# A change to a kernel

A Trainium2 kernel in raw Bass. Each change is traced through the code before it is run; then its result is given, and at the end why.

## The inputs

From the reference program:

~~~python
D_MODEL = 1024
BATCH = 1
SEQ = 1024
DEPTH = 1
PLE_DIM = 256
EPS = 1e-6
HG_HEADS = 4
HG_DK = 128
HG_DV = 128
HG_WIDTH = HG_HEADS * HG_DK
HG_CHUNK = 64
RET_HEADS = 4
RET_DK = 128
RET_DV = 256
RET_QK_WIDTH = RET_HEADS * RET_DK
RET_V_WIDTH = RET_HEADS * RET_DV
RET_CHUNK = 128
ROPE_BASE = 10000.0
IN_SPLITS = [HG_WIDTH, HG_WIDTH, HG_WIDTH, HG_WIDTH,
             RET_QK_WIDTH, RET_QK_WIDTH, RET_V_WIDTH, RET_V_WIDTH,
             D_MODEL, D_MODEL]
IN_TOTAL = sum(IN_SPLITS)
N_GROUPS = 4
EXPERTS_PER_GROUP = 8
N_EXPERTS = N_GROUPS * EXPERTS_PER_GROUP
TOP_K_IN_GROUP = 2
D_EXPERT = 256
kernel_name = 'hybrid_hgrn2_retention_hmoe_block'
_drawn_inputs = setup_inputs
def setup_inputs(seed: int = 0) -> dict:
    key = jax.random.key(seed)
    ks = jax.random.split(key, 24)
    f32 = jnp.float32
    def nrm(k, shape, fan):
        return jax.random.normal(k, shape, f32) * (fan ** -0.5)
    def gain(k, shape):
        return 1.0 + 0.02 * jax.random.normal(k, shape, f32)
    return {
        'x': jax.random.normal(ks[0], (BATCH, SEQ, D_MODEL), f32),
        'p': jax.random.normal(ks[1], (DEPTH, BATCH, SEQ, PLE_DIM), f32),
        'mix_norm': gain(ks[2], (DEPTH, D_MODEL)),
        'w_in': nrm(ks[3], (DEPTH, D_MODEL, IN_TOTAL), D_MODEL),
        'hg_lb_logits': 0.5 * jax.random.normal(ks[4], (DEPTH + 1, HG_WIDTH), f32),
        'hg_norm': gain(ks[5], (DEPTH, HG_DV)),
        'ret_norm': gain(ks[6], (DEPTH, RET_DV)),
        'w_branch_a': nrm(ks[7], (DEPTH, HG_WIDTH, D_MODEL), HG_WIDTH),
        'w_branch_b': nrm(ks[8], (DEPTH, RET_V_WIDTH, D_MODEL), RET_V_WIDTH),
        'w_out': nrm(ks[9], (DEPTH, D_MODEL, D_MODEL), D_MODEL),
        'ffn_norm': gain(ks[10], (DEPTH, D_MODEL)),
        'w_router_group': nrm(ks[11], (DEPTH, D_MODEL, N_GROUPS), D_MODEL),
        'b_router_group': 0.01 * jax.random.normal(ks[12], (DEPTH, N_GROUPS), f32),
        'w_router_expert': nrm(ks[13], (DEPTH, D_MODEL, N_EXPERTS), D_MODEL),
        'b_router_expert': 0.01 * jax.random.normal(ks[14], (DEPTH, N_EXPERTS), f32),
        'w_expert_gate': nrm(ks[15], (DEPTH, N_EXPERTS, D_MODEL, D_EXPERT), D_MODEL),
        'w_expert_up': nrm(ks[16], (DEPTH, N_EXPERTS, D_MODEL, D_EXPERT), D_MODEL),
        'w_expert_down': nrm(ks[17], (DEPTH, N_EXPERTS, D_EXPERT, D_MODEL), D_EXPERT),
        'ple_norm': gain(ks[18], (DEPTH, D_MODEL)),
        'w_ple_gate': nrm(ks[19], (DEPTH, D_MODEL, D_MODEL), D_MODEL),
        'w_ple_proj': nrm(ks[20], (DEPTH, PLE_DIM, D_MODEL), PLE_DIM),
        'final_norm': gain(ks[21], (D_MODEL,)),
    }
def setup_inputs(seed=0):
    import zlib
    import numpy as np
    out = dict(_drawn_inputs(seed))
    spreads = {}
    factors = {'hg_norm': 10.97,
     'ret_norm': 11.892,
     'b_router_group': 6.343,
     'b_router_expert': 14.468,
     'ple_norm': 64.0,
     'final_norm': 7.563,
     'ffn_norm': 3.167}
    for name, (base, spread) in spreads.items():
        noise = np.random.default_rng([zlib.crc32(name.encode()), seed]).standard_normal(out[name].shape)
        drawn = base * np.exp(spread * noise) if base else spread * noise
        out[name] = __import__('jax').numpy.asarray(drawn.astype(out[name].dtype))
    for name, factor in factors.items():
        out[name] = (out[name] * factor).astype(out[name].dtype)
    return out
~~~

## The kernel

This version passes the check below. Parts that the changes do not touch are left out, as marked.

~~~python
from contextlib import ExitStack
import numpy as np
import concourse.bass as bass
import concourse.mybir as mybir
F32 = mybir.dt.float32
F32R = mybir.dt.float32r
F16 = mybir.dt.float16
I32 = mybir.dt.int32
ALU = mybir.AluOpType
ACT = mybir.ActivationFunctionType
AX = mybir.AxisListType
P = 128
S = 1024
D = 1024
KT = D // P
TT = S // P
HALF = 512
# ... lines 18 to 35 left out
PLE = 256
# ... lines 37 to 43 left out
XS, YS = 4, 2
FAR = 1 << 20
# ... lines 46 to 56 stand in the diff
    def __init__(self, eng, sem, base=0):
        self.eng, self.sem, self.base, self.n = eng, sem, base, 0
# ... lines 59 to 62 left out
    def wait(self, n=None):
# ... lines 64 to 74 left out
def at(i, n):
    return isinstance(i, int) and i == n
def first(i):
    return at(i, 0)
def bc(ap, dim, n):
    a = ap.unsqueeze(dim)
    shape = list(a.shape)
    shape[dim] = n
    return a.to_broadcast(shape)
class Memory:
    sems = []
    @classmethod
    def recycle(cls, nc):
        nc.clear_and_free_semaphores(cls.sems)
        nc.all_engine_barrier()
        cls.sems.clear()
    def __init__(self, nc, stage):
        self.nc, self.stage, self.ctx = nc, stage, ExitStack()
# ... lines 93 to 96 left out
    def sb(self, name, shape, dt=F32):
        return self.ctx.enter_context(self.nc.sbuf_tensor(f"{self.stage}_{name}", shape, dt))
    def ps(self, name, shape):
        return self.ctx.enter_context(self.nc.psum_tensor(f"{self.stage}_{name}", shape, F32))
    def sem(self, name):
        self.sems.append(self.nc.alloc_semaphore(f"{self.stage}_{name}"))
        return self.sems[-1]
    def block(self):
        return self.ctx.enter_context(self.nc.Block())
def three_passes(nc, out, parts):
    n = len(parts)
    for k, (sh, sl, mh, ml) in enumerate(parts):
        nc.tensor.matmul(out, sh, mh, start=(k == 0), stop=False)
        nc.tensor.matmul(out, sh, ml, start=False, stop=False)
        mm = nc.tensor.matmul(out, sl, mh, start=False, stop=(k == n - 1))
    return mm
class Ring:
    def __init__(self, nc, m, kt, w, used, per=1, name="w", slots=None, asked=None, split=None):
        self.nc = nc
        self.raw, self.hi, self.lo = slots or Ring.slots(m, kt, w, name)
# ... lines 117 to 121 left out
    def slots(m, kt, w, name, raw=None):
# ... lines 123 to 128 left out
    def load(self, sp, i, u, src, kt=KT):
        if first(i) and self.asked:
            return
        if not first(i):
            sp.wait_ge(self.lo_ok, 2 * i - 1 + u)
        sp.dma_start(self.raw[:, u, 0:kt], src).then_inc(self.loaded[u], 16)
    def split_hi(self, act, i, u, kt=KT):
        act.wait_ge(self.loaded[u], 16 * i + 16)
        if not first(i):
            act.wait_ge(self.used, self.per * (2 * i - 1 + u))
        self.nc.scalar.copy(self.hi[:, u, 0:kt], self.raw[:, u, 0:kt]).then_inc(self.hi_ok, 1)
    def split_lo(self, dve, i, u, kt=KT):
        dve.wait_ge(self.hi_ok, 2 * i + u + 1)
        self.nc.vector.tensor_tensor(self.lo[:, u, 0:kt], self.raw[:, u, 0:kt],
                                     self.hi[:, u, 0:kt].bitcast(F32), ALU.subtract).then_inc(self.lo_ok, 1)
def normalised_values(nc, dram, kept):
# ... lines 145 to 150 left out
    with Memory(nc, "vals") as m:
        values, hT_hi, hT_lo, ident = kept["values"], kept["hT_hi"], kept["hT_lo"], kept["ident"]
        ring_raw, ring_hi, ring_lo = kept["weight_slots"]
        raw = nc.alloc_sbuf_tensor_at("vals_xT_raw", [P, KT, S], F32, offset=kept["hT_lo_at"])
# ... lines 155 to 163 left out
        x_in = [m.sem(f"x_in{t}") for t in range(TT)]
# ... lines 165 to 203 left out
        def _(sp):
# ... lines 205 to 255 left out
        def _(act):
# ... lines 257 to 338 left out
        def _(dve):
# ... lines 340 to 456 left out
        def _(pe):
# ... lines 458 to 487 left out
            def products(b, t):
# ... lines 489 to 504 left out
    cols = {"hgrn": (HF, HQ), "reten": (RQ + P, RK + P), "gate": (HGATE + 2 * P, HGATE + 3 * P)}[stage]
# ... lines 506 to 508 left out
    for half in halves:
        cols = slice(half * HALF, (half + 1) * HALF)
# ... lines 511 to 515 left out
def hgrn_heads(nc, dram, kept):
# ... lines 517 to 519 left out
    with Memory(nc, "hgrn") as m:
        raw, swapped, copied, swap_ok = kept["raw"], kept["swapped"], kept["copied"], kept["swap_ok"]
# ... lines 522 to 567 left out
        def _(sp):
# ... lines 569 to 579 left out
        def _(act):
# ... lines 581 to 634 left out
        def _(dve):
# ... lines 636 to 721 left out
        def _(pe):
# ... lines 723 to 744 left out
            def pair(i, n):
                if n == 0:
                    pe.wait_ge(k_ok, i + 1)
                    pe.wait_ge(q_ok, i + 1)
                    if i:
                        pe.wait_ge(masked, PAIRED * i)
                elif n == 1:
                    pe.wait_ge(q_scaled, i + 1)
                else:
                    pe.wait_ge(up, UP * i + 2 * n - 2)
                    pe.wait_ge(masked, PAIRED * i + n - 1)
                rhs = Q[:, i % 2] if n else q[:]
                for c in range(HG_NC):
                    r = HG_CHUNK * (c % 2)
                    mm = nc.tensor.matmul(pairs[r:r + HG_CHUNK, n % 2, c // 2, :], chunk(K[:, i % 2], c), chunk(rhs, c),
                                          start=True, stop=True)
                mm.then_inc(paired, 1)
# ... lines 762 to 802 left out
            for i in range(HG_HEADS):
                early = 1 if i == 0 else 0
# ... lines 805 to 832 left out
def retention_heads(nc, dram, kept):
    NC = TT
    with Memory(nc, "reten") as m:
# ... lines 836 to 838 left out
        raw, swapped, copied, swap_ok = kept["raw"], kept["swapped"], kept["copied"], kept["swap_ok"]
# ... lines 840 to 899 left out
        def _(sp):
# ... lines 901 to 925 left out
        def _(act):
# ... lines 927 to 980 left out
        def _(dve):
# ... lines 982 to 1098 left out
        def _(pe):
# ... lines 1100 to 1107 left out
            def head(i):
# ... lines 1109 to 1119 left out
                def pair(half):
                    if half or i:
                        pe.wait_ge(scored, 2 * i + half)
                    for j in range(4):
                        c = 4 * half + j
                        mm = nc.tensor.matmul(pairs[:, j, :], chunk(rot[:, 1, :], c), chunk(rot[:, 0, :], c),
                                              start=True, stop=True)
                    mm.then_inc(paired, 1)
# ... lines 1128 to 1173 left out
def gate_heads(nc, dram, kept):
# ... lines 1175 to 1179 left out
    with Memory(nc, "gate") as m:
# ... lines 1181 to 1183 left out
        board = Board(nc, kept["start"])
# ... lines 1185 to 1233 left out
        def bank(i):
# ... lines 1235 to 1243 left out
        def _(sp):
# ... lines 1245 to 1250 left out
            def load(p):
                for u, col in enumerate(couple_cols(p)):
                    if p:
                        sp.wait_ge(w_lo_ok, PARTS * (p - 1) + 6 + u)
                    else:
                        sp.wait_ge(ring.lo_ok, PLAIN - 3 + u)
                    sp.dma_start(ring.raw[:, u], w_in[:, :, col:col + P]).then_inc(loaded[u], 16)
# ... lines 1258 to 1275 left out
        def _(act):
# ... lines 1277 to 1281 left out
            def gate(t):
# ... lines 1283 to 1363 left out
        def _(dve):
# ... lines 1365 to 1483 left out
        def _(pe):
# ... lines 1485 to 1522 left out
class Board:
    def __init__(self, nc, start):
        self.nc, self.start = nc, start
    def at(self, name, kib, shape, dt=F32):
        return self.nc.alloc_sbuf_tensor_at(f"two_{name}", shape, dt, offset=self.start + int(kib * 1024))
    def pair(self, name, kib, shape):
        return self.at(name + "_raw", kib, shape), self.at(name + "_lo", kib, shape, F32R)
class ExpertRing:
# ... lines 1531 to 1556 left out
    def load(self, sp, dram, n):
        if n >= SLOTS:
            sp.wait_ge(self.used, n - SLOTS + 1)
        c = self.chunk_at(n)
        sp.dma_start(self.raw(n)[:], dram["w_e"][c * P:(c + 1) * P, :]).then_inc(self.landed[n % SLOTS], 16)
    def wait_landed(self, eng, n):
        eng.wait_ge(self.landed[n % SLOTS], 16 * (n // SLOTS) + 16)
    def split_hi(self, act, n):
        self.wait_landed(act, n)
        if n >= HI_SLOTS:
            act.wait_ge(self.used, n - HI_SLOTS + 1)
        self.nc.scalar.copy(self.high(n)[:], self.raw(n)[:]).then_inc(self.hi_ok, 1)
# ... lines 1569 to 1572 left out
def second_part(nc, dram, kept, out):
# ... lines 1574 to 1577 left out
    KP = PLE // P
    last = KT - 1
    with Memory(nc, "two") as m:
        board = Board(nc, kept["start"])
        ident = kept["ident"]
        m.sb("room", [P, int(ROOM * 256)])
        banks = m.ps("banks", [P, 8, HALF])
# ... lines 1585 to 1598 left out
        wo_parts = [(0, slice(0, KQ2)), (0, slice(KQ2, KT)), (HALF, slice(0, KT))]
# ... lines 1600 to 1604 left out
        wo_in, wo_later = [m.sem(f"wo_in{n}") for n in range(3)], m.sem("wo_later")
        x_in = [m.sem(f"x_in{t}") for t in range(TT)]
        m_hi_ok, m_lo_ok, last_hi_ok, last_lo_ok = (m.sem(n) for n in ("m_hi_ok", "m_lo_ok", "last_hi_ok", "last_lo_ok"))
        wo_hi_ok, wo_lo_ok = m.sem("wo_hi_ok"), m.sem("wo_lo_ok")
        out_full, evicted = m.sem("out_full"), m.sem("evicted")
        earlier_r, ones_r = (board.at(f"{name}_r", kib, [P, P], F16) for name, kib in (("earlier", 206.5625), ("ones", 146.3125)))
# ... lines 1611 to 1618 left out
        either, since = board.at("either", 145.8125, [P, T, E], F16), board.at("since", 146.8125, [P, T - 1, E], F16)
# ... lines 1620 to 1647 left out
        turned_ok, copied = ([m.sem(f"{n}{part}") for part in range(2)] for n in ("turned_ok", "copied"))
# ... lines 1649 to 1653 left out
        chunks = ExpertRing(nc, m, board)
# ... lines 1655 to 1677 left out
        over_at = {n: board.at(n, 205.8125 + i / 16, [P, 2, T]) for i, n in enumerate(names)}
# ... lines 1679 to 1682 left out
        f_hi = [board.at(f"f_hi{n}", kib, [P, 2, D], F32R) for n, kib in
                enumerate((8, RAW_AT[91 % SLOTS], RAW_AT[92 % SLOTS], HI_AT[0], HI_AT[1], HI_AT[2]))]
        f_raw, f_lo = zip(*((chunks.raw(CHUNKS + n)[:].rearrange("p (k d) -> p k d", k=2),
                             chunks.low(CHUNKS + n)[:].rearrange("p (k d) -> p k d", k=2)) for n in range(FINALS)))
        r = board.at("r", 16, [P, 2, 2, D])
        t_hi = board.at("t_hi", RAW_AT[93 % SLOTS], [P, 2, KT, P], F32R)
        t_lo = board.at("t_lo", RAW_AT[94 % SLOTS], [P, 2, KT, P], F32R)
        res = board.at("res", RAW_AT[95 % SLOTS], [P, 2, D])
        gate = board.at("gate", 0, [P, D])
# ... lines 1692 to 1697 stand in the diff
        summed3, mean3, rooted3, rstd3 = (m.sem(n) for n in ("summed3", "mean3", "rooted3", "rstd3"))
        gate_mm, proj_mm, gate_ok, mixed = (m.sem(n) for n in ("gate_mm", "proj_mm", "gate_ok", "mixed"))
# ... lines 1700 to 1706 stand in the diff
            return 2 * t + 3
        def proj_bank(t):
# ... lines 1709 to 1714 stand in the diff
            return (4 + t) % 8
        def merge_bank(c, n):
            return (4 if c % 2 == 0 else 0) + 2 * n
        def products(c, n, half):
# ... lines 1719 to 1728 left out
        def further(eng, n, before, body, after=None):
# ... lines 1730 to 1738 left out
        def _(dve):
            V = nc.vector
            def y_split(k):
                dve.wait_ge(y_hi_ok, k + 1)
                V.tensor_tensor(y_block(y_lo, k), y_block(y_raw, k), y_hi[:, k, :].bitcast(F32).rearrange(
                    "p (a b) -> p a b", b=P), ALU.subtract).then_inc(y_lo_ok, 1)
            def w_split(c, n):
                dve.wait_ge(w_hi_ok, 2 * c + n + 1)
                V.tensor_tensor(part_of(w_lo, c, n), part_of(w_raw, c, n), part_of(w_hi, c, n).bitcast(F32),
                                ALU.subtract).then_inc(w_lo_ok, 1)
            def gated_by(c, n, half=None):
                part = sig[:, n] if half is None else sig[:, n, half * HALF:(half + 1) * HALF]
                bank = merge_bank(c, n)
                sums = banks_at(bank, 2) if half is None else banks[:, bank + half, :]
                dve.wait_ge(multiplied, products(c, n, 1 if half is None else half))
# ... lines 1754 to 1856 left out
            def place_rows(a, b):
                n = b - a
                link(V.reduce_sum(rank[:, :, a:b], prod[:, :, 0:n], AX.X))
                link(V.tensor_tensor(onehot[:, :, a:b], bc(rank[:, :, a:b], 3, P),
                                     bc(bc(iota[:], 1, n), 1, 2), ALU.is_equal))
                marks["onehot", a] = steps.n
            wo_split(1, slice(0, 2), 2)
            wo_split(1, slice(2, KQ2), 3)
# ... lines 1865 to 1867 left out
            V.tensor_tensor(w_r[:], w_r[:], bc(gain_col[:], 2, R), ALU.mult).then_inc(gained_r, 1)
            dve.wait_ge(consts, 16 * 4)
            link(V.tensor_copy(earlier_r[:], earlier[:]))
            link(V.tensor_copy(ones_r[:], ones[:]))
            for q in range(4, 8):
                evict(q)
                if q == 4:
# ... lines 1875 to 1880 stand in the diff
                    dve.wait_ge(rows_out[t % 2], 16 * (t // 2))
                dve.wait_ge(evicted, 8 + t + 1 if half else t + 1)
                V.tensor_tensor(rows[:, t % 2, cols], x2[:, t, cols], gain_row[:, cols], ALU.mult).then_inc(row_gained, 1)
            for t in range(TT - 1):
                evict(8 + t)
# ... lines 1886 to 1891 stand in the diff
                if t == 5:
# ... lines 1893 to 1922 left out
            def x_lo(e):
                dve.wait_ge(xT_hi_ok, e + 1)
                V.tensor_tensor(xT_lo[e % 2][:].rearrange("p k t -> p (k t)"), banks_at(0, 2),
                                xT_hi[e % 2][:].bitcast(F32).rearrange("p k t -> p (k t)"), ALU.subtract).then_inc(xT_lo_ok, 1)
            def first_x_lo():
                for half, (ready, done) in enumerate(((first_hi, first_lo), (xT_hi_ok, xT_lo_ok))):
                    dve.wait_ge(ready, 1)
                    ks = slice(4 * half, 4 * half + 4)
                    V.tensor_tensor(xT_lo[0][:, ks, :], banks[:, half, :].rearrange("p (k t) -> p k t", t=P),
                                    xT_hi[0][:, ks, :].bitcast(F32), ALU.subtract).then_inc(done, 1)
# ... lines 1933 to 2040 left out
            def spill(j):
# ... lines 2042 to 2051 left out
                V.tensor_tensor(hT_lo[:, 0], banks[:, 4, 0:DE].rearrange("p (k t) -> p k t", k=KD),
                                hT_hi[:, 0].bitcast(F32), ALU.subtract).then_inc(o["hT_lo"], 1)
# ... lines 2054 to 2075 left out
            def low(t):
                if t == 0:
                    for half in range(2):
                        dve.wait_ge(t_hi_ok, half + 1)
                        ks = slice(4 * half, 4 * half + 4)
                        V.tensor_tensor(t_lo[:, 0, ks, :], banks[:, half, :].rearrange("p (k t) -> p k t", t=P),
                                        t_hi[:, 0, ks, :].bitcast(F32), ALU.subtract).then_inc(t_lo_ok, 1)
                    return
                dve.wait_ge(t_hi_ok, t + 2)
                V.tensor_tensor(t_lo[:, t % 2].rearrange("p k t -> p (k t)"), banks_at(0, 2),
                                t_hi[:, t % 2].bitcast(F32).rearrange("p k t -> p (k t)"), ALU.subtract).then_inc(t_lo_ok, 1)
# ... lines 2087 to 2090 left out
                V.reciprocal(stat[:, 3, t:t + 1], stat[:, 2, t:t + 1]).then_inc(rstd3, 1)
            def mix(t):
# ... lines 2093 to 2115 stand in the diff
                    V.tensor_tensor(res[:, u, cols], x2[:, t, cols], out_gain[:, cols], ALU.mult).then_inc(last_gain, 1)
                    if n == 1:
# ... lines 2118 to 2160 left out
        def _(sp):
# ... lines 2162 to 2175 left out
            sp.dma_start(wo_raw[0][:], w_out[:, 0:KQ2, 0:HALF]).then_inc(wo_in[0], 16)
# ... lines 2177 to 2186 left out
            sp.wait_ge(multiplied, products(last, 1, 1))
            sp.dma_start(wo_raw[1][:, 0:2, :], w_out[:, KQ2:KQ2 + 2, 0:HALF]).then_inc(wo_in[1], 16)
            sp.dma_start(wo_raw[1][:, 2:KQ2, :], w_out[:, KQ2 + 2:KT, 0:HALF]).then_inc(wo_later, 16)
            for t in range(TT):
                sp.dma_start(x2[:, t, :], dram["x"][t * P:(t + 1) * P, :]).then_inc(x_in[t], 16)
            sp.dma_start(wo_raw[2][:], w_out[:, :, HALF:D]).then_inc(wo_in[2], 16)
# ... lines 2193 to 2196 left out
                sp.dma_start(bias[:, 0:G], dram["b_rg"].to_broadcast([P, G])).then_inc(late_consts, 16)
                sp.dma_start(bias[:, G:R], dram["b_re"].to_broadcast([P, E])).then_inc(late_consts, 16)
# ... lines 2199 to 2207 stand in the diff
                tiles = 2 * n + 2
                sp.wait_ge(evicted, TT + tiles)
# ... lines 2210 to 2212 left out
                sp.wait_ge(summed, 2 * tiles)
                for part in range(2):
# ... lines 2215 to 2230 stand in the diff
                sp.wait_ge(gathered[e], 16)
            for n in (12, 13):
                chunks.load(sp, dram, n)
            for n in range(SLOTS, CHUNKS + FINALS):
                chunks.load(sp, dram, n)
            for n in range(LENT):
                last_chunk = max(c for c in range(CHUNKS + FINALS) if c % SLOTS == LENT_AT + n)
# ... lines 2238 to 2240 left out
            def spill(j):
                sp.wait_ge(chunks.used, CHUNKS + j)
# ... lines 2243 to 2247 left out
            sp.wait_ge(chunks.used, CHUNKS)
            further(sp, more_tiles, lambda: sp.wait_ge(over_placed, marks["owners"]), spill, lambda: sp.wait_ge(results_ok, 1))
            scatter_waits(sp)
            for t in range(TT + 2):
                if t < TT:
# ... lines 2253 to 2255 left out
                    for k in range(2):
                        sp.dma_start(r[:, u, k, :], dram["results"][k * S + t * P:k * S + (t + 1) * P, :]).then_inc(
# ... lines 2258 to 2263 stand in the diff
                    sp.wait_ge(res_ok, v + 1)
                    sp.dma_start(out[v * P:(v + 1) * P, cols], res[:, v % 2, cols]).then_inc(stored[v % 2], 16)
# ... lines 2266 to 2269 left out
        def _(act):
            A = nc.scalar
            def y_split(k):
                A.copy(y_hi[:, k, :].rearrange("p (a b) -> p a b", b=P), y_block(y_raw, k)).then_inc(y_hi_ok, 1)
            def w_split(c, n):
                act.wait_ge(w_loaded[n], 16 * c + 16)
                if c >= 2 or (n and c):
                    act.wait_ge(multiplied, products(c - 1, 1, 1) if n else products(c - 2, 0, 1))
                A.copy(part_of(w_hi, c, n), part_of(w_raw, c, n)).then_inc(w_hi_ok, 1)
# ... lines 2279 to 2282 left out
            A.activation(kept["staged"][:, 2:4], kept["sums"][:, 1], ACT.Sigmoid).then_inc(last_sig, 1)
            for c in range(last):
# ... lines 2285 to 2287 left out
                A.copy(m_hi[:, c], m_raw[:, c]).then_inc(m_hi_ok, 1)
            def wo_split(n, ks):
                A.copy(wo_hi[n][:, ks, :], wo_raw[n][:, ks, :]).then_inc(wo_hi_ok, 1)
            act.wait_ge(w_lo_ok, 2 * KT)
            act.wait_ge(wo_in[0], 16)
            wo_split(0, slice(0, KQ2))
            def last_half(half):
                cols = slice(half * HALF, (half + 1) * HALF)
                act.wait_ge(merged_ok, last + half + 1)
                A.copy(m_hi[:, last, cols], sig[:, 0, cols]).then_inc(last_hi_ok, 1)
# ... lines 2298 to 2302 left out
            act.wait_ge(wo_in[2], 16)
            for ks in (slice(0, 4), slice(4, 8)):
                wo_split(2, ks)
            def square(t, half):
                act.wait_ge(evicted, 8 + t + 1 if half else t + 1)
# ... lines 2308 to 2312 left out
            def copy(t, part):
                act.wait_ge(turned_ok[part], t + 1)
                if t >= 2:
                    act.wait_ge(routed, t - 1)
                A.copy(whole[:, t % 2, 4 * part:4 * part + 4, :], banks[:, part, :].rearrange("p (k t) -> p k t", t=P)
                       ).then_inc(copied[part], 1)
            act.wait_ge(late_consts, 16 * 8)
            for t in range(TT):
# ... lines 2321 to 2325 left out
                A.activation(stat[:, 3, t:t + 1], stat[:, 2, t:t + 1], ACT.Sqrt).then_inc(rooted, 1)
                act.wait_ge(rstd_ok, t + 1)
                act.wait_ge(row_gained, 2 * t + 2)
# ... lines 2329 to 2334 stand in the diff
                    act.wait_ge(chunks.used, chunks.place_of(e - 2, 1) + 1)
                A.copy(xT_hi[e % 2][:].rearrange("p k t -> p (k t)"), banks_at(0, 2)).then_inc(xT_hi_ok, 1)
            def h_hi(e):
# ... lines 2338 to 2340 left out
                A.copy(hT_hi[:, e % 2], banks[:, 4, 0:DE].rearrange("p (k t) -> p k t", k=KD)).then_inc(hT_hi_ok, 1)
            def store(e):
# ... lines 2343 to 2356 stand in the diff
                       ).then_inc(done, 1)
            for e in range(EXPERTS):
# ... lines 2359 to 2362 left out
                if e:
                    chunks.split_hi(act, ahead[0])
# ... lines 2365 to 2371 left out
                A.activation(silu[:, e % 2, :], banks[:, 2 + e % 2, 0:DE], ACT.Silu).then_inc(silu_ok, 1)
# ... lines 2373 to 2379 left out
            def f_split(n):
                chunks.wait_landed(act, CHUNKS + n)
# ... lines 2382 to 2396 left out
            A.copy(y_last[:, 0, 0:HALF], banks[:, 0, :]).then_inc(last_y, 1)
# ... lines 2398 to 2413 left out
            def high(t):
# ... lines 2415 to 2423 left out
                A.copy(t_hi[:, t % 2].rearrange("p k t -> p (k t)"), banks_at(0, 2)).then_inc(t_hi_ok, 1)
            def keep_product(t):
                act.wait_ge(proj_mm, t + 1)
                if t >= 2:
                    act.wait_ge(scattered[3 - t], 16 * len(range(3 - t, EXPERTS - 1, YS)))
                A.copy(kept_product(t), banks_at(proj_bank(t), 2)).then_inc(proj_kept, 1)
            def first_square(t):
                act.wait_ge(added, added_by(t))
                A.activation(sq3[:], x2[:, t, :], ACT.Square, scale=D ** -0.5, accum_out=stat[:, 0, t:t + 1]).then_inc(summed3, 1)
            def first_root(t):
                act.wait_ge(mean3, t + 1)
                A.activation(stat[:, 2, t:t + 1], stat[:, 1, t:t + 1], ACT.Sqrt).then_inc(rooted3, 1)
            def gates(t):
                act.wait_ge(rstd3, t + 1)
                for half in range(2):
                    cols = slice(half * HALF, (half + 1) * HALF)
                    act.wait_ge(gate_mm, 2 * t + half + 1)
                    if t >= 1:
                        act.wait_ge(mixed, 4 * t - 2 + 2 * half)
                    A.activation(gate[:, cols], banks[:, 2 + half, :], ACT.Sigmoid, scale=stat[:, 3, t:t + 1]).then_inc(gate_ok, 1)
            def second_square(t):
# ... lines 2445 to 2447 left out
                for half in range(2):
                    cols = slice(half * HALF, (half + 1) * HALF)
                    act.wait_ge(mixed, 4 * t + 2 * half + 2)
                    A.activation(sq3[:, cols], x2[:, t, cols], ACT.Square, scale=D ** -0.5,
                                 accum_out=stat[:, 4 + half, t:t + 1]).then_inc(summed4, 1)
            def second_root(t):
                act.wait_ge(mean4, t + 1)
                A.activation(stat[:, 7, t:t + 1], stat[:, 6, t:t + 1], ACT.Sqrt).then_inc(rooted4, 1)
            def last_gates():
# ... lines 2457 to 2463 stand in the diff
                                 scale=stat[:, 3, t:t + 1]).then_inc(gate_ok, 1)
                def square(n):
                    cols = LAST_PARTS[n][0]
                    act.wait_ge(summed4, 2 * t + n)
                    act.wait_ge(mixed, 4 * t + 2 * n + 2)
                    A.activation(sq3[:, cols], x2[:, t, cols], ACT.Square, scale=D ** -0.5,
# ... lines 2470 to 2475 left out
                A.activation(empty[:, 0:1], stat[:, 1, t:t + 1], ACT.Sqrt).then_inc(scaled_by, 1)
# ... lines 2477 to 2480 left out
                A.activation(res[:, u, HALF:D], res[:, u, HALF:D], ACT.Copy, scale=stat[:, 5, t:t + 1]).then_inc(scaled_by, 1)
# ... lines 2482 to 2506 left out
        def _(pool):
# ... lines 2508 to 2548 left out
        def _(pe):
            def tile(c):
                for n, (j0, kt) in enumerate(((0, KA), (KA, KB))):
# ... lines 2552 to 2556 left out
                    hi, lo = part_of(w_hi, c, n), part_of(w_lo, c, n)
# ... lines 2558 to 2570 left out
            def project(n, t, sums, between=None):
                first_k = wo_parts[n][1].start
                for k in range(first_k, wo_parts[n][1].stop):
                    if between is not None:
                        between(k)
                    hi, lo = (a[:, k, t * P:(t + 1) * P] for a in (m_hi, m_lo))
# ... lines 2577 to 2608 left out
            def router(t, part=None):
                if t and part != 1:
                    pe.wait_ge(placed, marks["logit", t - 1])
                for k in range(KT) if part is None else range(4 * part, 4 * part + 4):
                    if k % 4 == 0:
                        pe.wait_ge(copied[k // 4], t + 1)
# ... lines 2615 to 2628 left out
            def last_ranks(part):
                if part == 0:
                    pe.wait_ge(placed, marks["since", 5])
                    pe.wait_ge(evicted, 15)
                    nc.tensor.matmul(banks[:, 6, 0:2 * E], ones_r[:], bc(since[:, 6, :], 1, 2), start=True, stop=False,
# ... lines 2634 to 2636 left out
                nc.tensor.matmul(banks[:, 6, 0:2 * E], earlier_r[:], either[:, 6:8, :], start=False, stop=False,
# ... lines 2638 to 2640 left out
            def slots(a, b):
                pe.wait_ge(placed, marks["onehot", a])
                for t in range(a, b):
                    for k in range(2):
# ... lines 2645 to 2650 stand in the diff
                def between(k):
                    if t and k == 2:
# ... lines 2653 to 2659 left out
            for t in range(TT):
                pe.wait_ge(evicted, 4 + t + 1 if t >= 4 else t + 1)
# ... lines 2662 to 2666 left out
            turn(TT - 1, 1)
            router(TT - 1, 1)
# ... lines 2669 to 2675 stand in the diff
            mm.then_inc(slots_mm, 1)
            def turn_x(b, halfway=None):
# ... lines 2678 to 2682 left out
            def gate_up(u, part, hi, lo):
                sums = banks[:, 2 + u, :]
                for j in range(KT // 2):
                    k = part * KT // 2 + j
                    cols = slice(j * 2 * DE, (j + 1) * 2 * DE)
                    nc.tensor.matmul(sums, xT_hi[u][:, k, :], hi[:, cols], start=(k == 0), stop=False)
# ... lines 2689 to 2705 left out
            def turn_expert(e):
# ... lines 2707 to 2709 left out
                else:
                    for part in range(2):
                        pe.wait_ge(copied[part], TT)
                turn_x(e % XS, None if e else first_turned).then_inc(x_turned, 1)
            def last_down(e):
# ... lines 2715 to 2719 left out
                    return
# ... lines 2721 to 2735 stand in the diff
                    if e == 0:
# ... lines 2737 to 2775 left out
            def proj(t):
                if t == 0:
                    pe.wait_ge(f_lo_ok, 4)
# ... lines 2779 to 2787 stand in the diff
                    cols = slice(half * HALF, (half + 1) * HALF)
                    mm = three_passes(nc, banks[:, bank + half, :], [
                        (f_hi[1][:, k, t * P:(t + 1) * P], f_lo[1][:, k, t * P:(t + 1) * P], f_hi[0][:, k, cols], f_lo[0][:, k, cols])
                        for k in range(KP)])
                mm.then_inc(proj_mm, 1)
# ... lines 2793 to 2819 left out
            def gate_half(t, half):
                if t:
                    pe.wait_ge(gate_ok, 2 * t - 1 + half)
                gate_cols(t, slice(half * HALF, (half + 1) * HALF), banks[:, 2 + half, :])
# ... lines 2824 to 2844 stand in the diff
    c = {"ident": np.eye(P, dtype=f32)}
# ... lines 2846 to 2870 left out
def build(nc, dram, out):
    dram = dict(dram)
# ... lines 2873 to 2878 stand in the diff
    with Memory(nc, "kept") as top:
        kept = {"ident": top.sb("ident", [P, P])}
        with Memory(nc, "mix") as mix:
# ... lines 2882 to 2886 left out
            kept["asked"] = {stage: [mix.sem(f"{stage}_asked{u}") for u in range(2)]
                             for stage in ("hgrn", "reten", "gate")}
            kept["rstd"] = nc.alloc_sbuf_tensor_at("kept_rstd", [P, TT, HEADS], F32, offset=kept["start"] + RSTD_AT * 1024)
            kept["merge_asked"] = [nc.alloc_semaphore(f"merge_asked{u}") for u in range(2)]
            kept["merge_split"] = [nc.alloc_semaphore(f"merge_split_{part}") for part in ("hi", "lo")]
            kept["hold"], kept["staged"] = (Board(nc, kept["start"]).at(name, kib, [P, KT, S])[:, 0:KT // 2, HALF:S]
                                            for name, kib in (("hold", 0), ("staged", 32)))
            kept["sig_out"] = nc.alloc_semaphore("sig_out")
            kept["y_hi_ok"], kept["y_lo_ok"] = nc.alloc_semaphore("y_hi_ok"), nc.alloc_semaphore("y_lo_ok")
            kept["rstd_ok"], kept["silu_ok"] = mix.sem("rstd_ok"), mix.sem("silu_ok")
            kept["first_silu"] = Board(nc, kept["start"]).at("silu_g", 200, [P, S])
            kept["copied"], kept["swap_ok"] = mix.sem("copied"), mix.sem("swap_ok")
            for stage in ("hgrn", "reten", "gate"):
                kept[f"{stage}_split"] = [mix.sem(f"{stage}_split_{part}") for part in ("hi", "lo")]
# ... lines 2901 to 2906 left out
                    kept["raw"], kept["swapped"] = heads.sb("raw", [P, 2, S]), heads.sb("swapped", [P, 2, S])
# ... lines 2908 to 2914 left out
def layout(x, p, mix_norm, w_in, hg_lb_logits, hg_norm, ret_norm, w_branch_a, w_branch_b, w_out,
# ... lines 2916 to 2919 left out
    def chunks(gate, up, down, finals):
# ... lines 2921 to 2923 left out
        finals = [f.reshape(2, P, D).transpose(1, 0, 2).reshape(P, CHUNK) for f in finals]
# ... lines 2925 to 2943 left out
    dram = {n: nc.dram_tensor(n, a.shape, mybir.dt.from_np(a.dtype), kind="ExternalInput").ap()
            for n, a in arrays.items()}
# ... lines 2946 to 2949 left out
~~~

## The check

Each version is built for the chip and then run in the instruction-level simulator with its race detector on. The run must end, and the outputs must be finite and agree with the reference within bounds. A version can fail by a data race, a semaphore race, a deadlock, NaN or inf, wrong values, a read of memory that it has not written, or a refusal by the build. The simulator fills memory that was never written with NaN and refuses most reads of bytes that still belong to an earlier tile. The race detector takes semaphore waits and drains, with what follows from them, as order. Queue order serves between TensorE's matmuls and transposes, except in the row-tile case below; on another engine it does not order a compute instruction's write after an earlier compute instruction's read, whatever the distance. It also counts as data races, when nothing orders them, two engines on one PSUM bank and 32-partition quadrant, reads included; two matmuls from different row tiles of one tiling mode into one bank and quadrant; and two Pool instructions in which different Q7 cores both read or both write the same 16 partitions, the cores being counted from each operand's start partition. A wait on an engine's compute instruction covers its earlier compute instructions. Most reads of SBUF or PSUM bytes last written under another tensor's name are refused, padding included.

## Change 1, to the kernel above

~~~diff
--- before.py
+++ after.py
@@ -46,11 +46,12 @@
 CHUNK = 2048
 CHUNKS = 3 * EXPERTS
 FINALS = 6
-RAW_AT = (64, 192, 88, 96, 152, 160, 168, 120, 128, 136, 72, 80, 144, 184)
+RAW_AT = (96, 120, 128, 136, 152, 160, 168, 72, 80, 64, 192, 88, 144, 184)
 HI_AT = (46, 54, 104, 112)
 SLOTS, HI_SLOTS = len(RAW_AT), len(HI_AT)
 LENT_AT, LENT = 4, 3
 LEAD = 4
+EARLY = tuple(range(LEAD + 1, 8))
 ROOM_AT, ROOM = 184, 23.3125
 RSTD_AT = 206
 class Steps:
@@ -1692,6 +1693,17 @@
         out_gain = board.at("out_gain", 4, [P, D])
         sq3 = board.at("sq3", 40, [P, D])
         pr = [board.at("pr", HI_AT[3], [P, 2, D]), y]
+        early_w_raw, early_w_lo = board.pair("early_w", 192, [P, 2, D])
+        early_w_hi = board.at("early_w_hi", 64, [P, 2, D], F32R)
+        early_p_raw, early_p_lo = board.pair("early_p", 88, [P, 2, len(EARLY) * P])
+        early_p_hi = board.at("early_p_hi", 88 + len(EARLY), [P, 2, len(EARLY) * P], F32R)
+        early_w_in, early_p_in, early_back = wo_in
+        early_out = x_in[0:2]
+        early_hi_ok, early_lo_ok = wo_hi_ok, wo_lo_ok
+        early_mm, early_kept = last_lo_ok, last_hi_ok
+        LOADED, SPLITS, HALVES = 16, len(wo_parts) + 2, 2
+        early_rows = [board.at("early_rows", 8, [P, 2, D]), board.at("early_last", RAW_AT[91 % SLOTS], [P, 2, D])]
+        EARLY_BANKS = ((0, 1), (7, 2), (3, 6))
         results_ok, f_hi_ok, f_lo_ok, out_gain_in = (m.sem(n) for n in ("results_ok", "f_hi_ok", "f_lo_ok", "out_gain_in"))
         rows_in, stored = [m.sem(f"rows_in{u}") for u in range(2)], [m.sem(f"stored{u}") for u in range(2)]
         added, turned3, t_hi_ok, t_lo_ok = (m.sem(n) for n in ("added", "turned3", "t_hi_ok", "t_lo_ok"))
@@ -1700,7 +1712,7 @@
         summed4, mean4, rooted4, rstd4, res_ok = (m.sem(n) for n in ("summed4", "mean4", "rooted4", "rstd4", "res_ok"))
         half_down, last_y, rows_first, proj_kept = (m.sem(n) for n in ("half_down", "last_y", "rows_first", "proj_kept"))
         scaled_by, last_gain, last_part, last_stored = (m.sem(n) for n in ("scaled_by", "last_gain", "last_part", "last_stored"))
-        LAST_PARTS = [(slice(0, HALF), 2, 6, 0), (slice(HALF, HALF + 256), 3, 7, 0), (slice(HALF + 256, D), 4, 7, 256)]
+        LAST_PARTS = [(slice(0, HALF), 2), (slice(HALF, HALF + 256), 3), (slice(HALF + 256, D), 4)]
         marks = {}
         block = m.block()
         def added_by(t):
@@ -1709,6 +1721,9 @@
             return 2 - 2 * t if t < 2 else 4 + 2 * (t % 2)
         def kept_product(t):
             return pr[0][:, t, :] if t < 2 else pr[1][:, 3 - t, :]
+        def early_row(t):
+            n = EARLY.index(t)
+            return early_rows[n // 2][:, n % 2, :]
         def part_of(tile, c, n):
             return tile[:, 1] if n else tile[:, 0, 4 * (c % 2):4 * (c % 2) + 4]
         def first_bank(t):
@@ -1875,6 +1890,10 @@
                     wo_split(2, slice(0, 4), 4)
                 if q == 5:
                     wo_split(2, slice(4, 8), 5)
+            def early_split(n):
+                dve.wait_ge(early_hi_ok, SPLITS + n + 1)
+                raw, hi, lo = ((early_w_raw, early_w_hi, early_w_lo), (early_p_raw, early_p_hi, early_p_lo))[n]
+                V.tensor_tensor(lo[:], raw[:], hi[:].bitcast(F32), ALU.subtract).then_inc(early_lo_ok, 1)
             def gained_row(t, half):
                 cols = slice(half * HALF, (half + 1) * HALF)
                 if t >= 2:
@@ -1886,6 +1905,8 @@
                 for half in range(2):
                     gained_row(t, half)
                 statistics(t)
+                if t in (2, 3):
+                    early_split(t - 2)
                 if t == 4:
                     choose_experts(0, 4)
                     carry(1, 5)
@@ -2093,23 +2114,24 @@
                 u = t % 2
                 if t < LEAD:
                     dve.wait_ge(proj_kept, LEAD)
+                elif t == LEAD:
+                    dve.wait_ge(proj_mm, t + 1)
                 else:
-                    dve.wait_ge(proj_mm, t + 1)
+                    dve.wait_ge(early_back, LOADED + 16 * len(EARLY))
                 for half in range(2):
                     cols = slice(half * HALF, (half + 1) * HALF)
-                    products = kept_product(t)[:, cols] if t < LEAD else banks[:, 4 + 2 * u + half, :]
+                    products = kept_product(t)[:, cols] if t < LEAD else banks[:, 4 + half, :] if t == LEAD else early_row(t)[:, cols]
                     dve.wait_ge(gate_ok, 2 * t + half + 1)
                     V.tensor_tensor(gate[:, cols], products, gate[:, cols], ALU.mult).then_inc(mixed, 1)
                     dve.wait_ge(mixed, 4 * t + 2 * half + 1)
                     V.tensor_tensor(x2[:, t, cols], x2[:, t, cols], gate[:, cols], ALU.add).then_inc(mixed, 1)
             def last_mix():
                 t, u = TT - 1, (TT - 1) % 2
-                dve.wait_ge(proj_mm, t + 1)
+                dve.wait_ge(early_back, LOADED + 16 * len(EARLY))
                 dve.wait_ge(stored[u], 16 * (t // 2))
-                for n, (cols, _, bank, c) in enumerate(LAST_PARTS):
-                    width = cols.stop - cols.start
+                for n, (cols, _) in enumerate(LAST_PARTS):
                     dve.wait_ge(gate_ok, 2 * t + n + 1)
-                    V.tensor_tensor(gate[:, cols], banks[:, bank, c:c + width], gate[:, cols], ALU.mult).then_inc(mixed, 1)
+                    V.tensor_tensor(gate[:, cols], early_row(t)[:, cols], gate[:, cols], ALU.mult).then_inc(mixed, 1)
                     dve.wait_ge(mixed, 4 * t + 2 * n + 1)
                     V.tensor_tensor(x2[:, t, cols], x2[:, t, cols], gate[:, cols], ALU.add).then_inc(mixed, 1)
                     dve.wait_ge(mixed, 4 * t + 2 * n + 2)
@@ -2199,9 +2221,11 @@
             sp.dma_start(earlier[:], dram["earlier"]).then_inc(late_consts, 16)
             sp.dma_start(ones[:], dram["ones"]).then_inc(late_consts, 16)
             sp.dma_start(gain_row[:], dram["ffn_norm"].to_broadcast([P, D])).then_inc(late_consts, 16)
+            finals = dram["w_e"][CHUNKS * P:(CHUNKS + 2) * P, :].rearrange("(n p) (k d) -> n p k d", p=P, k=2)
             sp.wait_ge(out_full, 8)
-            for n in range(LENT_AT):
-                chunks.load(sp, dram, n)
+            sp.dma_start(early_w_raw[:], finals[0]).then_inc(early_w_in, 16)
+            sp.dma_start(early_p_raw[:], finals[1][:, :, EARLY[0] * P:]).then_inc(early_p_in, 16)
+            chunks.load(sp, dram, 0)
             def two_tiles(n):
                 return dram["x2"][2 * n * P:2 * (n + 1) * P, :].rearrange("(t p) d -> p t d", p=P)
             for n in range(LENT):
@@ -2215,16 +2239,21 @@
                     sp.wait_ge(turned_ok[part], tiles)
                 chunks.load(sp, dram, LENT_AT + n)
             sp.wait_ge(out_full, 16)
-            for n in (7, 8):
+            for n in (1, 2):
                 chunks.load(sp, dram, n)
             sp.wait_ge(row_gained, 2 * TT)
             sp.wait_ge(summed, 2 * TT)
-            chunks.load(sp, dram, 9)
+            chunks.load(sp, dram, 3)
             sp.wait_ge(routed, TT)
-            chunks.load(sp, dram, 10)
+            chunks.load(sp, dram, 7)
             for u in range(2):
                 sp.wait_ge(rows_out[u], 16 * TT // 2)
-            chunks.load(sp, dram, 11)
+            chunks.load(sp, dram, 8)
+            for n in range(len(EARLY)):
+                sp.wait_ge(early_kept, HALVES + 2 * n + 2)
+                sp.dma_start(dram["early"][n * P:(n + 1) * P, :], y[:, n % 2, :]).then_inc(early_out[n % 2], 16)
+            for n in (9, 10, 11):
+                chunks.load(sp, dram, n)
             sp.wait_ge(slots_ok, 1)
             sp.wait_ge(slots_mm, 2)
             for e in range(2):
@@ -2258,6 +2287,9 @@
                             rows_first if t == 0 and k == 0 else rows_in[u], 16)
                 if t == 1:
                     sp.dma_start(out_gain[:], dram["final_norm"].to_broadcast([P, D])).then_inc(out_gain_in, 16)
+                    sp.wait_ge(proj_mm, LEAD + 1)
+                    for n, v in enumerate(EARLY):
+                        sp.dma_start(early_row(v), dram["early"][n * P:(n + 1) * P, :]).then_inc(early_back, 16)
                 if t >= 2:
                     v = t - 2
                     cols = slice(0, HALF if v == TT - 1 else D)
@@ -2329,6 +2361,12 @@
                 A.activation(rows[:, t % 2, :], rows[:, t % 2, :], ACT.Copy, scale=stat[:, 4, t:t + 1]).then_inc(row_ok, 1)
                 act.wait_ge(row_ok, t + 1)
                 act.dma_start(dram["rows"][t * P:(t + 1) * P, :], rows[:, t % 2, :]).then_inc(rows_out[t % 2], 16)
+                if t == 1:
+                    act.wait_ge(early_w_in, LOADED + 16)
+                    A.copy(early_w_hi[:], early_w_raw[:]).then_inc(early_hi_ok, 1)
+                if t == 2:
+                    act.wait_ge(early_p_in, LOADED + 16)
+                    A.copy(early_p_hi[:], early_p_raw[:]).then_inc(early_hi_ok, 1)
             def x_hi(e):
                 act.wait_ge(x_turned, e + 1)
                 if e >= 2:
@@ -2343,14 +2381,29 @@
                 act.wait_ge(chunks.used, chunks.place_of(e, 2) + 1)
                 if e >= YS:
                     act.wait_ge(scattered[e % YS], 16 * (e // YS))
+                else:
+                    act.wait_ge(early_out[e], LOADED + 16 * len(EARLY[e::2]))
                 for half in range(2):
                     A.copy(y[:, e % YS, half * HALF:(half + 1) * HALF], banks[:, 5 + half, :]).then_inc(y_ok, 1)
+            def keep_early(n, half):
+                act.wait_ge(early_mm, HALVES + 2 * n + half + 1)
+                if n >= 2 and half == 0:
+                    act.wait_ge(early_out[n % 2], LOADED + 16 * (n // 2))
+                A.copy(y[:, n % 2, half * HALF:(half + 1) * HALF], banks[:, EARLY_BANKS[n][half], :]).then_inc(early_kept, 1)
             act.wait_ge(out_full, 16)
-            for n in range(HI_SLOTS):
-                chunks.split_hi(act, n)
+            chunks.split_hi(act, 0)
+            chunks.split_hi(act, 1)
+            keep_early(0, 0)
+            keep_early(0, 1)
+            chunks.split_hi(act, 2)
+            keep_early(1, 0)
             act.wait_ge(placed, marks["exps"])
             A.activation(g4s[:], g4s[:], ACT.Exp).then_inc(exps, 1)
             A.activation(p2[:], den[:], ACT.Exp).then_inc(exps, 1)
+            keep_early(1, 1)
+            keep_early(2, 0)
+            keep_early(2, 1)
+            chunks.split_hi(act, 3)
             for half, (ready, done) in enumerate(((first_turned, first_hi), (x_turned, xT_hi_ok))):
                 act.wait_ge(ready, 1)
                 A.copy(xT_hi[0][:, 4 * half:4 * half + 4, :], banks[:, half, :].rearrange("p (k t) -> p k t", t=P)
@@ -2457,7 +2510,7 @@
                 t, u = TT - 1, (TT - 1) % 2
                 act.wait_ge(rstd3, t + 1)
                 def part(n):
-                    cols, bank, _, _ = LAST_PARTS[n]
+                    cols, bank = LAST_PARTS[n]
                     act.wait_ge(gate_mm, 2 * t + n + 1)
                     act.wait_ge(mixed, 4 * t - 2 + 2 * min(n, 1))
                     A.activation(gate[:, cols], banks[:, bank, 0:cols.stop - cols.start], ACT.Sigmoid,
@@ -2645,6 +2698,18 @@
                         mm = nc.tensor.matmul(banks[:, 4, 0:E], onehot[:, k, t, :], valued[:, k, t, :],
                                               start=(t == 0 and k == 0), stop=(t == TT - 1 and k == 1))
                 return mm
+            def early_half(n, half):
+                cols = slice(half * HALF, (half + 1) * HALF)
+                rows_ = slice(n * P, (n + 1) * P)
+                if n == 0:
+                    pe.wait_ge(copied[half], TT)
+                three_passes(nc, banks[:, EARLY_BANKS[n][half], :], [
+                    (early_p_hi[:, k, rows_], early_p_lo[:, k, rows_], early_w_hi[:, k, cols], early_w_lo[:, k, cols])
+                    for k in range(KP)]).then_inc(early_mm, 1)
+            def stay_warm(n):
+                pe.wait_ge(early_kept, HALVES + 1)
+                for _ in range(n):
+                    nc.tensor.matmul(banks[:, 0, :], earlier_r[:], bc(earlier_r[:], 1, 4), start=True, stop=True)
             pe.wait_ge(wo_lo_ok, 5)
             pe.wait_ge(gained_r, 1)
             def before(t):
@@ -2669,7 +2734,13 @@
             slots(0, 4)
             slots(4, 6)
             last_ranks(0)
+            pe.wait_ge(early_lo_ok, SPLITS + 2)
+            early_half(0, 0)
+            early_half(0, 1)
+            pe.wait_ge(evicted, 16)
+            early_half(1, 0)
             last_ranks(1)
+            early_half(1, 1)
             slots(6, 8).then_inc(slots_mm, 1)
             for n, src in enumerate((since[:, 6, :], either[:, 6, :], either[:, 7, :])):
                 mm = nc.tensor.matmul(banks[:, 5, 0:E], ones_r[:], src, start=(n == 0), stop=(n == 2))
@@ -2721,15 +2792,16 @@
                 if e:
                     pe.wait_ge(y_ok, 2 * e)
                 down(e % 2, chunks.high(n), chunks.low(n)).then_inc(chunks.used, 1)
-            def stay_warm(n):
-                pe.wait_ge(evicted, 16)
-                for _ in range(n):
-                    nc.tensor.matmul(banks[:, 7, :], earlier_r[:], bc(earlier_r[:], 1, 4), start=True, stop=True)
-            stay_warm(18)
+            early_half(2, 0)
+            early_half(2, 1)
+            stay_warm(28)
+            pe.wait_ge(early_kept, HALVES + 2)
             turn_expert(0)
             for e in range(EXPERTS):
                 if e:
                     pe.wait_ge(xT_lo_ok, e + 1)
+                if e < 2:
+                    pe.wait_ge(early_kept, HALVES + 4 + 2 * e)
                 if e >= 2:
                     pe.wait_ge(h_ok, e - 1)
                 for part in range(2):
@@ -2779,9 +2851,7 @@
                 elif t == 1:
                     pe.wait_ge(last_y, 2)
                     pe.wait_ge(y_ok, 2 * EXPERTS - 2)
-                elif t >= LEAD + 2:
-                    pe.wait_ge(mixed, 4 * t - 4)
-                elif t >= LEAD:
+                elif t == LEAD:
                     pe.wait_ge(proj_kept, t - 1)
                 bank = proj_bank(t)
                 for half in range(2):
@@ -2824,21 +2894,18 @@
             for t in range(LEAD + 1):
                 proj(t)
             turn_rows(0)
-            proj(LEAD + 1)
             for t in range(TT):
                 if t:
                     pe.wait_ge(t_lo_ok, t + 2)
                 gate_half(t, 0)
                 if t + 1 < TT:
                     turn_rows(t + 1)
-                if LEAD + 1 <= t < TT - 1:
-                    proj(t + 1)
                 if t < TT - 1:
                     gate_half(t, 1)
             t = TT - 1
             pe.wait_ge(gate_ok, 2 * t)
             pe.wait_ge(mixed, 4 * t)
-            for cols, bank, _, _ in LAST_PARTS[1:]:
+            for cols, bank in LAST_PARTS[1:]:
                 gate_cols(t, cols, banks[:, bank, 0:cols.stop - cols.start])
 def shape_constants():
     f32 = np.float32
@@ -2873,6 +2940,7 @@
     Memory.sems.clear()
     dram["rows"] = nc.dram_tensor("rows", [S, D], F32, kind="Internal").ap()
     dram["results"] = nc.dram_tensor("results", [PAIRS, D], F32, kind="Internal").ap()
+    dram["early"] = nc.dram_tensor("early", [len(EARLY) * P, D], F32, kind="Internal").ap()
     dram["x2"] = nc.dram_tensor("x2", [2 * LENT * P, D], F32, kind="Internal").ap()
     dram["quarter_sums"] = nc.dram_tensor("quarter_sums", [4, 2, P, KT // 2, HALF], F32, kind="Internal").ap()
     dram["sigs"] = nc.dram_tensor("sigs", [KT, P, KT // 2, HALF], F32, kind="Internal").ap()
~~~

### Trace

1. Hunks in order.
- `RAW_AT` is permuted and `EARLY` = (5, 6, 7) is added.
- New boards: `early_w` raw/lo, `early_w_hi`, `early_p` raw/lo, `early_p_hi`, `early_rows`, `early_last`. Semaphore aliases go onto `wo_in`, `x_in[0:2]`, `wo_hi_ok`, `wo_lo_ok`, `last_lo_ok`, `last_hi_ok`. `EARLY_BANKS` is added and `LAST_PARTS` loses two fields.
- DVE: `early_split` at t = 2 and 3; `mix` and `last_mix` read `early_row`.
- SP: loads finals 0 and 1 early, reorders chunk loads 0 to 11, stores `y` to `dram["early"]`, reads it back at t = 1.
- ACT: high splits at t = 1 and 2, `keep_early`, a new order of `split_hi`, a new wait in `store`.
- PE: six `early_half` calls, `stay_warm` moved to bank 0, waits on `early_kept`, projections 5 to 7 removed.
- A DRAM tensor `early` of 384 x 1024 is added.

2. Slot addresses. A slot is 2048 x 4 B = 8 KiB. Both tuples hold the same 14 addresses, and indices 4, 5, 6 stay at 152, 160, 168. By guard: 192, 88 and 96 still load after `out_full` 8; 120 and 128 (chunks 1, 2) after `out_full` 16; 136 (chunk 3) after `row_gained` and `summed`; 72 (chunk 7) after `routed`; 80 (chunk 8) after `rows_out`. Each physical address keeps its old guard. Address 64 is now first written by ACT after `early_w_in`, whose DMA follows `out_full` 8.

3. Does the tail collide under the permutation? 91 to 95 mod 14 are 7 to 11: `f_hi[1]` at 72, `f_hi[2]` at 80, `t_hi` at 64, `t_lo` at 192, `res` at 88. Finals 96 to 101 take indices 12, 13, 0, 1, 2, 3: 144, 184, 96, 120, 128, 136. All are disjoint, and disjoint from the printed HI_AT addresses. Index-based reuse is unchanged.

4. Early boards. `early_w` raw is 192..200 and its high part 64..72. `early_p` is 2 x 384 x 4 = 3 KiB: raw and low 88..91, high 91..94, inside the 88..96 slot. Chunks 9, 10 and 11, which overwrite 64, 192 and 88, load only after `early_kept` reaches 8, so all six halves have been multiplied and copied. The source `finals[1][:, :, 640:]` is [128, 2, 384], matching the destination. `early_half(n)` takes columns n*128, which are tokens of tile 5 + n, as `proj` does with `f_hi[1]`.

5. Semaphore values. `wo_in[0]` and `wo_in[1]` each stand at 16, and the early loads bring 32, which ACT waits for as `LOADED + 16`. `wo_in[2]` goes 16 to 64 with three readbacks; DVE waits 16 + 48 = 64. The sum is full, so no partial increment of the three can satisfy it. High splits: printed `wo_split` calls give 1 + 2 + 2 = 5 on both sides (`pe.wait_ge(wo_lo_ok, 5)` agrees), so SPLITS = 5, early values 6 and 7. `x_in[0]` becomes 32, then 48; `x_in[1]` becomes 32. `store(0)` waits 16 + 16*2 = 48 and `store(1)` waits 32.

6. Can two increments race on `early_out[0]`? `keep_early(2, 0)` waits 32 before overwriting `y[:, 0]`; SP issues the n = 2 store only at `early_kept` 8, after that wait. Ordered. `early_mm` starts at 2 from the last two halves of the merge split; PE adds 3 to 8 much later, behind projections that consumed it.

7. `early_kept` order on ACT is (0,0)=3, (0,1)=4, (1,0)=5, (1,1)=6, (2,0)=7, (2,1)=8. PE's `stay_warm` on bank 0 waits 3, which covers the bank 0 read; `turn_expert(0)` waits 4, which covers bank 1. The e = 0 gate product on bank 2 waits 6; e = 1 on bank 3 waits 8.

8. Bank 6 and `down(0)`: could it start before 8? `down` needs the turned hidden rows, which depend on `A.activation(silu...)`, and that follows `keep_early(2, 1)` on ACT. A wait on an ACT product covers its earlier compute instructions. Bank 6 before `early_half(2, 1)`: DVE's ranks in it lead to `onehot` 6, which `slots(6, 8)` waits for. Bank 7 has `evicted` 16. Banks 0 and 1 have `copied[half]` at TT. Bank 2 and 3's router-era users are left out; `early_half(1, 1)` and `(2, 0)` come after `last_ranks(1)`, whose own waits are in left-out lines.

9. Does ACT wait in a cycle? ACT holds `split_hi` 0, 1 (chunk 1 needs `out_full` 16 and earlier turns), then keeps 0 and (1,0). `early_half(0, 0)` follows `slots(4, 6)`, `last_ranks(0)` and DVE's low splits at t = 2, 3; those splits wait on ACT's copies at t = 1, 2, already earlier. `keep_early(2, 0)` waits for SP's n = 0 store; SP reaches it after `routed` and `rows_out`, which need only DVE and earlier ACT work. SP's chunk 3 load precedes that, so `split_hi(3)` is met.

10. The remaining cycle question: does DVE wait for `exps`, or for `hi_ok` 3 or 4, before marking `onehot` 4 or 6? The DVE lines are left out. Exponents come after `keep_early(1, 0)`, whose PE half needs only `onehot` 0 and 4, `since` 5 and evictions. `split_hi(3)` now follows `keep_early(2, 1)`. Nothing printed shows DVE consuming chunk 3 before the one-hot marks, so this stays a residual risk.

11. `y` as a staging buffer. Its address is left out. `keep_early` writes it before `store(0)` did. At that moment the output projections read by PE up to `evicted` 15 are finished and the last router half is issued. The printed slot and HI addresses do not name `y`; no conflict can be shown. On `n = 2` the overwrite is held by step 6.

12. Readback. At t = 1 SP waits `proj_mm` 5, so PE is finished with `f_hi[0]` (8..16) and `f_hi[1]` (72..80), where `early_rows` and `early_last` lie. `r` begins at 16. DRAM read after write: `store(0)` and `store(1)` waited for 48 and 32, and `proj(1)` waits `y_ok`, so `proj_mm` carries completion. Can `proj(4)` be reached while SP waits? It needs `proj_kept` 3, from ACT copies gated by scatters SP has already passed, and rows of t = 0 and 1 are already requested. No cycle appears.

13. Last phase. `mix(4)` reads banks 4 and 5 as `proj_bank(4)` = 4. Tiles 5, 6 and 7 read `early_row`, indices 0, 1, 2, each written in full 1024 columns. Removed waits on `mixed` guarded banks of projections that no longer exist. Printed unpackings of `LAST_PARTS` all use two fields.

14. The riskiest new access is the reuse of `f_hi` bytes by the readback, closed by `sp.wait_ge(proj_mm, LEAD + 1)`, and the early banks, closed by the `early_kept` waits. A deadlock through left-out DVE order or an alias of `y` is the remaining danger. The forecast is a pass.

Verdict before the run: it passes the check (chance of passing: 73 in 100).

### Result

The version passed the check. It also gave the right result on a Trainium2 chip.

## Why change 1 passed

A near version failed with a semaphore race:

~~~text
SemaphoreRace: Activation (I-8771) waits for semaphore $215 two_over_scattered >= 16, which can be met by SP (I-8312) (incremented it to 16) and also by SP (I-8313) (incremented it to 32): on hardware the wait may pass after either.
~~~

From that version to this one (the hunks that bear on the fault; 9 others are left out):

~~~diff
--- before.py
+++ after.py
@@ -101,5 +101,5 @@
         return self.ctx.enter_context(self.nc.psum_tensor(f"{self.stage}_{name}", shape, F32))
     def sem(self, name):
-        self.sems.append(self.nc.alloc_semaphore(f"{self.stage}_{name}")) if not name.startswith("early_") else self.sems.append(self.sems[-1])
+        self.sems.append(self.nc.alloc_semaphore(f"{self.stage}_{name}"))
         return self.sems[-1]
     def block(self):
@@ -1698,7 +1698,9 @@
         early_p_raw, early_p_lo = board.pair("early_p", 88, [P, 2, len(EARLY) * P])
         early_p_hi = board.at("early_p_hi", 88 + len(EARLY), [P, 2, len(EARLY) * P], F32R)
-        early_w_in, early_p_in, early_hi_ok, early_lo_ok = (m.sem(n) for n in ("early_w_in", "early_p_in", "early_hi_ok", "early_lo_ok"))
-        early_mm, early_kept = m.sem("early_mm"), m.sem("early_kept")
-        early_out, early_back = [m.sem(f"early_out{u}") for u in range(2)], m.sem("early_back")
+        early_w_in, early_p_in, early_back = wo_in
+        early_out = x_in[0:2]
+        early_hi_ok, early_lo_ok = wo_hi_ok, wo_lo_ok
+        early_mm, early_kept = last_lo_ok, last_hi_ok
+        LOADED, SPLITS, HALVES = 16, len(wo_parts) + 2, 2
         early_rows = [board.at("early_rows", 8, [P, 2, D]), board.at("early_last", RAW_AT[91 % SLOTS], [P, 2, D])]
         EARLY_BANKS = ((0, 1), (7, 2), (3, 6))
@@ -2361,8 +2363,8 @@
                 act.dma_start(dram["rows"][t * P:(t + 1) * P, :], rows[:, t % 2, :]).then_inc(rows_out[t % 2], 16)
                 if t == 1:
-                    act.wait_ge(early_w_in, 16)
+                    act.wait_ge(early_w_in, LOADED + 16)
                     A.copy(early_w_hi[:], early_w_raw[:]).then_inc(early_hi_ok, 1)
                 if t == 2:
-                    act.wait_ge(early_p_in, 16)
+                    act.wait_ge(early_p_in, LOADED + 16)
                     A.copy(early_p_hi[:], early_p_raw[:]).then_inc(early_hi_ok, 1)
             def x_hi(e):
~~~

The easiest place to break was the reuse of old semaphores for the early transfers. `early_w_in, early_p_in, early_back = wo_in` gives the two early loads a semaphore each and the three readbacks the third; an earlier load brought each to 16. Each early load adds 16, so `act.wait_ge(early_w_in, LOADED + 16)` and `act.wait_ge(early_p_in, LOADED + 16)` ask for 32, and one load alone can bring each to it.

The near version sent every name beginning with `early_` through `self.sems.append(self.sems[-1])`. All early names were therefore one semaphore, the one allocated last, which the message calls `two_over_scattered`. Its ACT waits asked for 16. The message has two SP increments, I-8312 to 16 and I-8313 to 32, likely the `early_w_raw` and `early_p_raw` loads. Either may land first, so ACT could copy a tile whose load had not landed.

The deciding rule is in the message: a wait must not be one that either of two increments can meet when nothing orders them. The skill's DMA page supports it, since the completions of DMAs in flight together are not ordered with one another, and it wants one semaphore per in-flight slot. No chip run of the near version is shown.

The trace in hindsight. The forecast was right. Step 5 decided it: it counts 16 to 32 on two separate semaphores, and 16 to 64 on `wo_in[2]`, where only the full sum serves. Step 6 adds the order on `early_out[0]`.

False: step 5, "printed wo_split calls give 1 + 2 + 2 = 5 on both sides"; the printed calls are 3 on ACT and 4 on DVE, and the total of 5 rests on `SPLITS` and `pe.wait_ge(wo_lo_ok, 5)`. Step 10, "needs only `onehot` 0 and 4"; `early_half(1, 0)` also follows the waits for `early_lo_ok` 7 and `copied[half]` at `TT`. Step 9, "which need only DVE and earlier ACT work"; ACT's `copy` waits for `routed` before it overwrites `whole`, and PE's `router` waits for that copy, so by this use `routed` needs PE's work too, though its increment is in left-out lines.

Steps 8, 10 and 11 leaned on left-out lines. The pass settles their doubts: bank users, the `exps` cycle and the address of `y`.

To carry over. When a change reuses finished semaphores for new DMAs, check that each in-flight transfer that is waited for alone has its own, that the old count is added to every wait, and that a wait shared by several transfers asks for their full sum.
